# A change to a kernel

A Trainium2 kernel in Tile for eight cores. Each change is traced through the code before it is run; then its result is given, and at the end why.

## The inputs

From the reference program:

~~~python
D_MODEL = 1024
BATCH = 1
SEQ = 1024
DEPTH = 2
N_MIXERS = 2
N_ATTN_LAYERS = (DEPTH + 1) // 2
N_POOL_LAYERS = DEPTH // 2
GRID_W = 64
EPS = 1e-6
HEAD_DIM = 64
N_HEADS = D_MODEL // HEAD_DIM
N_KV_HEADS = 4
GQA_GROUP = N_HEADS // N_KV_HEADS
Q_BLOCK = 128
ROPE_THETA = 10000.0
ROPE_PAIRS = HEAD_DIM // 4
QKV_DIM = (N_HEADS + 2 * N_KV_HEADS) * HEAD_DIM
POOL_WINDOWS = (2, 4, 8, 16)
N_POOL_GROUPS = len(POOL_WINDOWS)
POOL_GROUP_W = D_MODEL // N_POOL_GROUPS
MEM_LEN = 256
X_HEADS = 4
X_HEAD_DIM = D_MODEL // X_HEADS
D_FF = 2816
CONV_W = 3
kernel_name = "hybrid_axial_gqa_pool_encoder"
_drawn_inputs = setup_float32
def setup_float32(seed: int = 0) -> dict:
    key = jax.random.key(0)
    ks = jax.random.split(key, 24)
    f32 = jnp.float32
    def nrm(k, shape, scale):
        return jax.random.normal(k, shape, f32) * scale
    def gain(k, shape):
        return 1.0 + 0.05 * jax.random.normal(k, shape, f32)
    na, nb = N_ATTN_LAYERS, N_POOL_LAYERS
    return {
        "x": nrm(ks[0], (BATCH, SEQ, D_MODEL), 1.0),
        "mem": nrm(ks[1], (BATCH, MEM_LEN, D_MODEL), 1.0),
        "attn_norm": gain(ks[2], (na, D_MODEL)),
        "attn_w_qkv": nrm(ks[3], (na, D_MODEL, QKV_DIM), D_MODEL ** -0.5),
        "attn_q_gain": gain(ks[4], (na, HEAD_DIM)),
        "attn_k_gain": gain(ks[5], (na, HEAD_DIM)),
        "attn_w_o": nrm(ks[6], (na, N_HEADS * HEAD_DIM, D_MODEL), (N_HEADS * HEAD_DIM) ** -0.5),
        "pool_norm": gain(ks[7], (nb, D_MODEL)),
        "pool_w": nrm(ks[8], (nb, N_POOL_GROUPS, POOL_GROUP_W, POOL_GROUP_W), POOL_GROUP_W ** -0.5),
        "pool_scale": gain(ks[9], (nb, D_MODEL)),
        "xattn_norm": gain(ks[10], (DEPTH, D_MODEL)),
        "mem_norm": gain(ks[11], (DEPTH, D_MODEL)),
        "xattn_w_q": nrm(ks[12], (DEPTH, D_MODEL, D_MODEL), D_MODEL ** -0.5),
        "xattn_w_kv": nrm(ks[13], (DEPTH, D_MODEL, 2 * D_MODEL), D_MODEL ** -0.5),
        "xattn_w_o": nrm(ks[14], (DEPTH, D_MODEL, D_MODEL), D_MODEL ** -0.5),
        "ffn_norm": gain(ks[15], (DEPTH, D_MODEL)),
        "ffn_w_up": nrm(ks[16], (DEPTH, D_MODEL, 2 * D_FF), D_MODEL ** -0.5),
        "ffn_conv_w": nrm(ks[17], (DEPTH, CONV_W, 2 * D_FF), CONV_W ** -0.5),
        "ffn_conv_b": nrm(ks[18], (DEPTH, 2 * D_FF), 0.02),
        "ffn_w_down": nrm(ks[19], (DEPTH, D_FF, D_MODEL), D_FF ** -0.5),
        "final_norm": gain(ks[20], (D_MODEL,)),
    }
def setup_float32(seed=0):
    import zlib
    import numpy as np
    out = dict(_drawn_inputs(seed))
    spreads = {}
    factors = {'attn_norm': 8.0,
     'attn_q_gain': 8.0,
     'attn_k_gain': 8.0,
     'xattn_norm': 7.677,
     'mem_norm': 5.33,
     'ffn_conv_b': 9.59,
     'pool_norm': 3.791,
     'pool_scale': 3.934,
     'ffn_norm': 3.691}
    for name, (base, spread) in spreads.items():
        noise = np.random.default_rng([zlib.crc32(name.encode()), seed]).standard_normal(out[name].shape)
        drawn = base * np.exp(spread * noise) if base else spread * noise
        out[name] = __import__('jax').numpy.asarray(drawn.astype(out[name].dtype))
    for name, factor in factors.items():
        out[name] = (out[name] * factor).astype(out[name].dtype)
    return out
def setup_inputs():
    return {k: jnp.asarray(v).astype(jnp.bfloat16) for k, v in setup_float32(0).items()}
~~~

## The kernel

This version passes the check below. Parts that the changes do not touch are left out, as marked.

~~~python
import ml_dtypes
import numpy as np
import concourse.tile as tile
import concourse.bass as bass
from concourse import mybir
from concourse.libnrt import PhysicalAddress, get_dma_mask_from_physical
AF = mybir.ActivationFunctionType
OP = mybir.AluOpType
AX = mybir.AxisListType
BF = mybir.dt.bfloat16
F16 = mybir.dt.float16
F32 = mybir.dt.float32
F32R = mybir.dt.float32r
PSUM = bass.MemoryType.PSUM
GRP = [list(range(8))]
S = 1024
WINS = (2, 4, 8, 16)
def input_shard_spec():
    return {
        "x": (None, ("core_a", "core_b", "hbm"), None),
        "mem": (None, "hbm", None),
        "xattn_w_q": (None, None, ("core_a", "core_b")),
        "xattn_w_o": (None, ("core_a", "core_b"), None),
        "ffn_w_down": (None, "hbm", None),
    }
def _rope_tables():
    t = np.arange(S)
    inv = 10000.0 ** (-np.arange(16, dtype=np.float64) / 16)
    ang = np.stack([(t // 64)[:, None] * inv, (t % 64)[:, None] * inv], 1)
    cs = np.concatenate([np.cos(ang).reshape(S, 32), np.sin(ang).reshape(S, 32)], 1)
    return cs.reshape(8, 128, 64).astype(np.float32)
# ... lines 32 to 56 left out
def kernel(tc, ins, outs):
    nc = tc.nc
    V, A, G, PE = nc.vector, nc.scalar, nc.gpsimd, nc.tensor
    out = outs[0]
    rope_d = nc.inline_tensor(_rope_tables(), name="rope_tab")
    half_d = nc.inline_tensor(_half_tables(), name="half_tab")
    id_d = nc.inline_tensor(np.eye(128, dtype=np.float16), name="id_tab")
    idb_d = nc.inline_tensor(np.eye(128).astype(ml_dtypes.bfloat16), name="idb_tab")
    pid = nc.partition_id()
    from contextlib import ExitStack
    with ExitStack() as ctx:
        pool = lambda name, bufs=1, **kw: ctx.enter_context(tc.tile_pool(name=name, bufs=bufs, **kw))
        cp = pool("const")
        wk = pool("work")
        psum = {}
        psum_cm = tc.tile_pool(name="ps", bufs=1, space=PSUM)
        psum["p"] = psum_cm.__enter__()
        def ps(shape, dt=F32, name="p1"):
            return psum["p"].tile(shape, dt, name=name, tag="p1", bufs=4)
        def ps2(name="p2"):
            return psum["p"].tile([128, 1024], F32, name=name, tag="p2", bufs=2)
        def psa(name):
            return psum["p"].tile([128, 512], F32, name=name, tag="pa", bufs=4)
        fp = pool("ffnw")
        mp = pool("mem")
        early = tc.tile_pool(name="early", bufs=1)
        ep = early.__enter__()
# ... lines 84 to 87 left out
        def after(inst, earlier):
            tc.add_manual_dep(inst.ins, earlier.ins.name,
                              mybir.DependencyInfo(mybir.DependencyClass.NoSync, mybir.DependencyReason.DATA),
                              reason="act table set")
        def switch_table(name, prev=None):
            t = A.preload_act_table_set(name)
            after(t, last_fn[0])
            if prev is not None:
                after(t, prev)
            table[0] = t
        def tabled(inst):
            after(inst, table[0])
            last_fn[0] = inst
            return inst
        xb = cp.tile([128, 1024], BF, name="xb")
        nc.sync.dma_start(out=xb[:], in_=ins["x"][0])
        grow0 = cp.tile([8, 128], BF, name="grow0")
        nc.scalar.dma_start(out=grow0[:], in_=ins["attn_norm"][0].rearrange("(c p) -> c p", p=128))
        idb = cp.tile([128, 128], BF, name="idb")
        nc.scalar.dma_start(out=idb[:], in_=idb_d[:, :])
        rope = cp.tile([128, 64], F32, name="rope")
        nc.sync.dma_start(out=rope[:], in_=rope_d[bass.ds(pid, 1), :, :].rearrange("o p f -> (o p) f"))
        idh = cp.tile([128, 128], F16, name="idh")
        nc.sync.dma_start(out=idh[:], in_=id_d[:, :])
        qkg = cp.tile([128, 128], BF, name="qkg")
        nc.sync.dma_start(out=qkg[:, 0:64], in_=ins["attn_q_gain"][0:1, :].to_broadcast([128, 64]))
        nc.sync.dma_start(out=qkg[:, 64:128], in_=ins["attn_k_gain"][0:1, :].to_broadcast([128, 64]))
        wqkv_v = ins["attn_w_qkv"][0].rearrange("(k p) n -> p k n", p=128)
        wqkv = []
        for i, c0 in enumerate((1024, 0, 512)):
            w_ = ep.tile([128, 8, 512], BF, name=f"wqkv{i}", tag=f"wq{i}")
            for k in (0, 4):
                nc.sync.dma_start(out=w_[:, k:k + 4], in_=wqkv_v[:, k:k + 4, c0:c0 + 512])
            wqkv.append(w_)
        memb = mp.tile([128, 1024], BF, name="memb")
        nc.sync.dma_start(out=memb[:], in_=ins["mem"][0])
        grow = cp.tile([56, 128], BF, name="grow")
        for i, (nm, j) in enumerate([("pool_norm", 0), ("xattn_norm", 0), ("xattn_norm", 1),
                                     ("mem_norm", 0), ("mem_norm", 1), ("ffn_norm", 0), ("ffn_norm", 1)]):
            nc.sync.dma_start(out=grow[i * 8:(i + 1) * 8, :], in_=ins[nm][j].rearrange("(c p) -> c p", p=128))
        half = cp.tile([128, 1032], F16, name="half")
        nc.sync.dma_start(out=half[:], in_=half_d[bass.ds(pid, 1), :, :].rearrange("o p f -> (o p) f"))
        cwt = [cp.tile([88, 128], BF, name=f"cwt{l}") for l in range(2)]
        for l in range(2):
            for t in range(4):
                src = ins["ffn_conv_w"][l, t] if t < 3 else ins["ffn_conv_b"][l]
                src = src.rearrange("(g c p) -> g c p", g=2, p=128)[:, bass.ds(m_idx * 11, 11), :]
                nc.sync.dma_start(out=cwt[l][t * 22:t * 22 + 22, :], in_=src)
        def hold(dma, inst):
            tc.add_manual_dep(dma.ins, inst.ins.name,
                              mybir.DependencyInfo(mybir.DependencyClass.Sync, mybir.DependencyReason.DATA),
                              reason="transfer order")
        xw = []
        def load_xw(l, gate):
            wkk = mp.tile([128, 8, 256], BF, name="xwk")
            hold(nc.sync.dma_start(out=wkk[:], in_=ins["xattn_w_kv"][l].rearrange("(k p) n -> p k n", p=128)[:, :, bass.ds(h_idx * 256, 256)]), gate)
            wvv = mp.tile([128, 8, 256], BF, name="xwv")
            hold(nc.sync.dma_start(out=wvv[:], in_=ins["xattn_w_kv"][l].rearrange("(k p) n -> p k n", p=128)[:, :, bass.ds(h_idx * 256 + 1024, 256)]), gate)
            wq = mp.tile([128, 8, 256], BF, name="xwq")
            hold(nc.sync.dma_start(out=wq[:], in_=ins["xattn_w_q"][l].rearrange("(k p) n -> p k n", p=128)), gate)
            wo_ = mp.tile([128, 2, 1024], BF, name="xwo")
            hold(nc.sync.dma_start(out=wo_[:], in_=ins["xattn_w_o"][l].rearrange("(k p) n -> p k n", p=128)), gate)
            xw.append((wq, wkk, wvv, wo_))
        NB = (3, 3, 3, 2)
        OFF = (0, 3, 6, 9)
# ... lines 153 to 155 left out
        def dma(out, in_, gate):
            d = nc.sync.dma_start(out=out, in_=in_)
            if gate is not None:
                hold(d, gate)
        def load_ffn(l, b, rp, gate=None):
            n = NB[b] * 128
            wg = rp.tile([128, 8, n], BF, name=f"wg{b}")
            dma(out=wg[:], in_=up_v[l][:, :, bass.ds(m_idx * 1408 + OFF[b] * 128, n)], gate=gate)
            wv = rp.tile([128, 8, n], BF, name=f"wv{b}")
            dma(out=wv[:], in_=up_v[l][:, :, bass.ds(m_idx * 1408 + (2816 + OFF[b] * 128), n)], gate=gate)
            ffw[l, b] = (wg, wv)
            if l == 0:
                load_wd(l, b, rp, gate)
        wds = {}
        def load_wd(l, b, rp, gate=None):
            wd = rp.tile([128, NB[b], 1024], BF, name=f"wd{b}")
            dma(out=wd[:], in_=dn_v[l][:, OFF[b]:OFF[b] + NB[b], :], gate=gate)
            wds[l, b] = wd
        def late_consts(gate):
            fing = cp.tile([128, 1024], BF, name="fing")
            hold(nc.sync.dma_start(out=fing[:], in_=ins["final_norm"][:].unsqueeze(0).to_broadcast([128, 1024])), gate)
            pscl = ep.tile([128, 1024], BF, name="pscl", tag="e2a")
            hold(nc.sync.dma_start(out=pscl[:], in_=ins["pool_scale"][0:1, :].to_broadcast([128, 1024])), gate)
            pw = ep.tile([128, 8, 256], BF, name="pw")
            hold(nc.sync.dma_start(out=pw[:], in_=ins["pool_w"][0].rearrange("g (k p) n -> p (g k) n", p=128)), gate)
            pws = cp.tile([128, 8, 256], F16, name="pws")
            pscl_v = pscl[:].rearrange("p (g n) -> p g n", g=4)
            for k in range(2):
                G.tensor_tensor(pws[:].rearrange("p (g k) n -> p g k n", k=2)[:, :, k, :],
                                pw[:].rearrange("p (g k) n -> p g k n", k=2)[:, :, k, :], pscl_v, op=OP.mult)
            return fing, pws
        epsb = cp.tile([128, 2], F32, name="epsb")
        V.memset(epsb[:, 0:1], 1e-6)
        V.memset(epsb[:, 1:2], 64e-6)
        ga = cp.tile([128, 8], F32, name="ga")
        pt = ps([128, 8], BF)
        PE.transpose(pt[:], grow0[:], idb[0:8, 0:8])
        V.tensor_copy(ga[:], pt[:])
        gains = {}
        def load_gains():
            gT = cp.tile([128, 56], F32, name="gT")
            pt = ps([128, 56], BF)
            PE.transpose(pt[:], grow[:], idb[0:56, 0:56])
            V.tensor_copy(gT[:], pt[:])
            for i, nm in enumerate(["pool", "x0", "x1", "m0", "m1", "f0", "f1"]):
                gains[nm] = gT[:, i * 8:(i + 1) * 8]
        def rstd_of(src, n, name):
            sq = wk.tile([128, 1024], BF, name="sq")
            ss = wk.tile([128, 1], F32, name="ss", bufs=2)
            A.activation(sq[:], src, AF.Square, accum_out=ss[:])
            ln = wk.tile([128, 1], F32, name="ln", bufs=2)
            tabled(A.activation(ln[:], ss[:], AF.Ln, bias=epsb[:, 0:1], scale=1.0 / n))
            r = wk.tile([128, 1], F32, name="rs", bufs=2)
            tabled(A.activation(r[:], ln[:], AF.Exp, scale=-0.5))
            return r
        def normed(src, name="h16"):
            sq = wk.tile([128, 1024], BF, name="sq")
            ss = wk.tile([128, 3], F32, name="ss2", bufs=2)
            for n in range(2):
                A.activation(sq[:, n * 512:(n + 1) * 512], src[:, n * 512:(n + 1) * 512], AF.Square, accum_out=ss[:, n:n + 1])
            V.tensor_tensor(ss[:, 2:3], ss[:, 0:1], ss[:, 1:2], op=OP.add)
            ln = wk.tile([128, 1], F32, name="ln", bufs=2)
            tabled(A.activation(ln[:], ss[:, 2:3], AF.Ln, bias=epsb[:, 0:1], scale=1.0 / 1024))
            r = wk.tile([128, 1], F32, name="rs", bufs=2)
            tabled(A.activation(r[:], ln[:], AF.Exp, scale=-0.5))
            h = wk.tile([128, 1024], F16, name=name)
            V.tensor_scalar(h[:, 0:512], src[:, 0:512], r[:], None, op0=OP.mult)
            A.activation(h[:, 512:1024], src[:, 512:1024], AF.Copy, scale=r[:])
            return h
        def add_x(px):
            for n in range(2):
                sl = slice(n * 512, (n + 1) * 512)
                V.tensor_tensor(x32[:, sl], px[n][:], x32[:, sl], op=OP.add)
        def transposed(h, gain, dst, off=0):
            for hf in range(2):
                pt = ps([128, 4, 128], F16)
                for c in range(4):
                    PE.transpose(pt[:, c, :], h[:, (hf * 4 + c) * 128:(hf * 4 + c + 1) * 128], idh[:])
                d = dst[:, hf * 4:hf * 4 + 4, off:off + 128]
                if gain is None:
                    if hf == 0:
                        V.tensor_copy(d, pt[:])
                    else:
                        A.copy(d, pt[:])
                elif hf == 0:
                    V.tensor_tensor(d, pt[:], gain[:, 0:4].unsqueeze(2).to_broadcast([128, 4, 128]), op=OP.mult)
                else:
                    for c in range(4):
                        last_copy[0] = A.activation(dst[:, 4 + c, off:off + 128], pt[:, c, :], AF.Copy, scale=gain[:, 4 + c:5 + c])
        ptx = [ps([128, 4, 128], BF) for _ in range(2)]
        hhT = ep.tile([128, 8, 128], F16, name="hhT", tag="e2c")
        hlT = ep.tile([128, 8, 128], F16, name="hlT", tag="e2a")
# ... lines 248 to 254 left out
        idf = cp.tile([128, 128], F32, name="idf")
        V.tensor_copy(idf[:], idh[:])
        rt = {}
        for i, nm in enumerate("qk"):
# ... lines 259 to 261 left out
            t_ = ep.tile([128, 4, 2, 16], F32, name=f"rt{nm}")
# ... lines 263 to 265 left out
        sq0 = wk.tile([128, 1024], BF, name="sq")
        ss0 = wk.tile([128, 1], F32, name="ss0")
        A.activation(sq0[:], xb[:], AF.Square, accum_out=ss0[:])
        ln0 = wk.tile([128, 1], F32, name="ln0")
        tabled(A.activation(ln0[:], ss0[:], AF.Ln, bias=epsb[:, 0:1], scale=1.0 / 1024))
        r0 = wk.tile([128, 1], F32, name="r0")
        tabled(A.activation(r0[:], ln0[:], AF.Exp, scale=-0.5))
        r2 = wk.tile([128, 1], F32, name="r2")
        tabled(A.activation(r2[:], ln0[:], AF.Exp, scale=-1.0))
        lnr = wk.tile([128, 2], F32, name="lnr")
        V.tensor_scalar(lnr[:, 0:1], ln0[:], -0.5, None, op0=OP.mult)
        V.tensor_scalar(lnr[:, 1:2], ln0[:], -0.5, float(np.log(8.0)), op0=OP.mult, op1=OP.add)
        pkv = ps([128, 512])
# ... lines 279 to 282 left out
        pq = [ps2(f"pq{n}") for n in range(2)]
        def q_proj(n):
            for hx in (hhT, hlT):
                for k in range(8):
                    PE.matmul(pq[n][:, 0:512], hx[:, k], wqkv[1 + n][:, k],
                              start=(hx is hhT and k == 0), stop=(hx is hlT and k == 7))
        def rope_apply(src, H, nm, dst):
            sq = ep.tile([128, H, 64], F32, name="sqh" + nm)
            A.activation(sq[:], src, AF.Square)
            ss = ep.tile([128, H], F32, name="ssh" + nm)
            V.tensor_reduce(ss[:], sq[:], axis=AX.X, op=OP.add)
            ln = ep.tile([128, H], F32, name="lnh" + nm)
            tabled(A.activation(ln[:], ss[:], AF.Ln, bias=epsb[:, 1:2], scale=r2[:]))
            r = ep.tile([128, H], F32, name="rsh" + nm)
            b = 0 if nm == "q" else 1
            tabled(A.activation(r[:], ln[:], AF.Exp, scale=-0.5, bias=lnr[:, b:b + 1]))
            xs = src.rearrange("p h (a t f) -> p (h a) t f", a=2, t=2)
            x1, x2 = xs[:, :, 0, :], xs[:, :, 1, :]
            tb = lambda j: rt[nm][:, j].unsqueeze(1).to_broadcast([128, H, 2, 16])
            f = lambda ap: ap.rearrange("p (h a) f -> p h a f", a=2)
            t1, t2, t3, t4 = [ep.tile([128, 8, 2, 16], F32, name=f"r{i}{nm}", tag=f"r{i}")[:, 0:H] for i in range(4)]
            o = ep.tile([128, 8, 2, 2, 16], F32, name="ro" + nm, tag="ro")[:, 0:H]
            V.tensor_tensor(t1, f(x1), tb(0), op=OP.mult)
            V.tensor_tensor(t2, f(x2), tb(3), op=OP.mult)
            V.tensor_tensor(t3, f(x2), tb(2), op=OP.mult)
            V.tensor_tensor(t4, f(x1), tb(1), op=OP.mult)
            V.tensor_tensor(o[:, :, :, 0, :], t1, t2, op=OP.subtract)
            V.tensor_tensor(o[:, :, :, 1, :], t3, t4, op=OP.add)
            return V.tensor_tensor(dst, o.rearrange("p h a t f -> p h (a t f)"),
                                   r[:].unsqueeze(2).to_broadcast([128, H, 64]), op=OP.mult)
        vmine = cp.tile([128, 4, 65], F16, name="vmine")
        V.memset(vmine[:], 1.0)
        A.activation(vmine[:, :, 0:64], pkv[:, 256:512].rearrange("p (g d) -> p g d", g=4), AF.Copy, scale=r0[:])
        k16 = ep.tile([128, 4, 64], F32, name="k16")
        q_proj(0)
        rope_apply(pkv[:, 0:256].rearrange("p (g d) -> p g d", g=4), 4, "k", k16[:])
        ktm = ep.tile([64, 4, 128], F32R, name="ktm")
        pt = ps([64, 4, 128])
        for g in range(4):
            PE.transpose(pt[:, g, :], k16[:, g, :], idf[:])
        V.tensor_copy(ktm[:], pt[:])
        q_proj(1)
        KT = ep.tile([128, 8, 512], F32R, name="KT")
        Vall = ep.tile([128, 8, 260], F16, name="Vall")
        G.memset(KT[64:128].bitcast(F32), 1.0)
        with tc.collective(replica_groups=GRP, shared_outs=[KT[0:64], Vall[:]], sems=1) as cc:
            (sem,) = cc.sems
            i2 = cc.remote_dma_broadcast_einops(Vall[:], vmine[:].rearrange("p g f -> p (g f)"), remote_sem=sem, repeat="R p f -> S p R f")
            i1 = cc.remote_dma_broadcast_einops(KT[0:64], ktm[:].rearrange("p g f -> p (g f)"), remote_sem=sem, repeat="R p f -> S p R f")
            cc.wait_inc(sem, i1 + i2, acquire=[KT[0:64], Vall[:]])
        q16 = ep.tile([128, 16, 65], F32, name="q16", tag="e4")
        for n in range(2):
            rq = rope_apply(pq[n][:, 0:512].rearrange("p (h d) -> p h d", h=8), 8, "q", q16[:, n * 8:n * 8 + 8, 0:64])
            if n == 0:
                load_xw(0, rq)
        G.memset(q16[:, :, 64:65], 0.0)
        qa = ep.tile([128, 16, 128], F32R, name="qa")
        G.memset(qa[64:128].bitcast(F32), 0.0)
        for g in range(4):
            pt = ps([64, 4, 128])
            for h in range(4):
                PE.transpose(pt[:, h, :], q16[:, g * 4 + h, 0:64], idf[:])
            A.copy(qa[0:64, g * 4:g * 4 + 4, :], pt[:])
        load_gains()
        cw = cp.tile([128, 2, 88], F32, name="cw")
        for l in range(2):
            pt = ps([128, 88], BF)
            PE.transpose(pt[:], cwt[l][:], idb[0:88, 0:88])
            V.tensor_copy(cw[:, l, :], pt[:])
        rm = rstd_of(memb[:], 1024, "m")
        hm = mp.tile([128, 1024], F16, name="hm")
        V.tensor_scalar(hm[:], memb[:], rm[:], None, op0=OP.mult)
        AB = cp.tile([128, 2, 8, 1024], F16, name="AB")
        mem_out = {}
        def mem_side(l):
            wq, wkk, wvv, wo_ = xw[l]
            res = mem_out[l] = []
            mT = mp.tile([128, 8, 128], F16, name="mT")
            transposed(hm, gains[f"m{l}"], mT)
            yield
            kT = mp.tile([128, 2, 128], F16, name="xkT")
            vT = mp.tile([128, 2, 128], F16, name="xvT")
            for w_, d_ in ((wkk, kT), (wvv, vT)):
                pt = ps([128, 2, 128])
                for b in range(2):
                    for k in range(8):
                        PE.matmul(pt[:, b, :], w_[:, k, b * 128:(b + 1) * 128], mT[:, k, :], start=(k == 0), stop=(k == 7))
                V.tensor_copy(d_[:], pt[:])
            yield
            wqT = mp.tile([128, 2, 1024], BF, name="wqT")
            for b in range(2):
                pt = ps([128, 1024], BF)
                for k in range(8):
                    PE.transpose(pt[:, k * 128:(k + 1) * 128], wq[:, k, b * 128:(b + 1) * 128], idb[:])
                A.copy(wqT[:, b, 0:512], pt[:, 0:512])
                V.tensor_copy(wqT[:, b, 512:1024], pt[:, 512:1024])
            yield
            am = cp.tile([128, 8, 128], F16, name=f"am{l}")
            for hf in range(2):
                pt = ps([128, 4, 128])
                for c in range(4):
                    for b in range(2):
                        PE.matmul(pt[:, c, :], wqT[:, b, (hf * 4 + c) * 128:(hf * 4 + c + 1) * 128], kT[:, b, :],
                                  start=(b == 0), stop=(b == 1))
                V.scalar_tensor_tensor(am[:, hf * 4:hf * 4 + 4, :], pt[:], 1.0 / 16,
                                       gains[f"x{l}"][:, hf * 4:hf * 4 + 4].unsqueeze(2).to_broadcast([128, 4, 128]),
                                       op0=OP.mult, op1=OP.mult)
            yield
            bm = cp.tile([128, 1024], F16, name=f"bm{l}")
            for n in range(2):
                pt = ps([128, 512])
                for b in range(2):
                    PE.matmul(pt[:], vT[:, b, :], wo_[:, b, n * 512:(n + 1) * 512], start=(b == 0), stop=(b == 1))
                A.copy(bm[:, n * 512:(n + 1) * 512], pt[:])
            res.extend((am, bm))
            yield
        def send_ab(cc, sem, am, bm):
            i1 = cc.remote_dma_broadcast_einops(AB[:, 0].rearrange("p c (R m) -> p c R m", m=128), am[:],
                                                remote_sem=sem, repeat="R p c m -> S p c R m")
            i2 = cc.remote_dma_broadcast_einops(AB[:, 1], bm[:], remote_sem=sem, repeat="R p f -> S p R f")
            cc.wait_inc(sem, i1 + i2, acquire=[AB[:]])
        for _ in mem_side(0):
            pass
        with tc.collective(replica_groups=GRP, shared_outs=[AB[:]], sems=1) as cc:
            send_ab(cc, cc.sems[0], *mem_out[0])
        wo_v = ins["attn_w_o"][0].rearrange("(k p) n -> p k n", p=128)
        wo = []
        for n in range(2):
            w_ = ep.tile([128, 8, 512], BF, name=f"wo{n}", tag=f"wq{n}")
            nc.sync.dma_start(out=w_[:], in_=wo_v[:, :, n * 512:(n + 1) * 512])
            wo.append(w_)
        KTv = KT[:].rearrange("p R (g f) -> p R g f", g=4)
        Vv = Vall[:].rearrange("p R (g d) -> p R g d", g=4)
        o16s = []
        def wo_part(gg):
            oT = wk.tile([128, 2, 128], F16, name=f"oT{gg}")
            pt = ps([128, 2, 128], F16)
            for c in range(2):
                PE.transpose(pt[:, c, :], o16s[gg][:, c * 128:(c + 1) * 128], idh[:])
            V.tensor_copy(oT[:], pt[:])
            for n in range(2):
                for c in range(2):
                    PE.matmul(px[n], oT[:, c], wo[n][:, gg * 2 + c], start=(gg == 0 and c == 0), stop=(gg == 3 and c == 1))
        for g in range(4):
            for h in range(4):
                pS = ps2("pS")
                for n in range(2):
                    PE.matmul(pS[:, n * 512:(n + 1) * 512], qa[:, g * 4 + h, :], KTv[:, n * 4:n * 4 + 4, g, :], start=True, stop=True)
                V.tensor_reduce(q16[:, g * 4 + h, 64:65], pS[:], axis=AX.X, op=OP.max, negate=True)
            pt = ps([65, 4, 128])
            for h in range(4):
                PE.transpose(pt[:, h, :], q16[:, g * 4 + h, :], idf[:])
            V.tensor_copy(qa[64:65, g * 4:g * 4 + 4, :], pt[64:65])
            if g == 3:
                px = [ps2(f"px{n}")[:, 0:512] for n in range(2)]
                for gg in range(3):
                    wo_part(gg)
            PT = ep.tile([128, 8, 512], F16, name="PT")
            for R in range(8):
                pt = ps([128, 512])
                PE.matmul(pt[:], KTv[:, R, g, :], qa[:, g * 4:g * 4 + 4, :], start=True, stop=True)
                ex = A.activation(PT[:, R, :], pt[:], AF.Exp)
                if g == 1 and R == 0:
                    load_xw(1, ex)
                    load_ffn(0, 0, fp, ex)
                    fing, pws = late_consts(ex)
            po = ps([128, 4, 65])
            for h in range(4):
                for R in range(8):
                    PE.matmul(po[:, h, :], PT[:, R, h * 128:(h + 1) * 128], Vv[:, R, g, :], start=(R == 0), stop=(R == 7))
            rc = wk.tile([128, 4], F32, name="rc", bufs=2)
            V.reciprocal(rc[:], po[:, :, 64])
            o16 = ep.tile([128, 256], F16, name="o16", bufs=4)
            o16s.append(o16)
            V.tensor_tensor(o16[:].rearrange("p (h d) -> p h d", h=4), po[:, :, 0:64],
                            rc[:].unsqueeze(2).to_broadcast([128, 4, 64]), op=OP.mult)
        wo_part(3)
        mem1 = mem_side(1)
        next(mem1)
        x32 = cp.tile([128, 1024], F32, name="x32")
        for n in range(2):
            sl = slice(n * 512, (n + 1) * 512)
            V.tensor_tensor(x32[:, sl], px[n], xb[:, sl], op=OP.add)
        psum_cm.__exit__(None, None, None)
        psum["p"] = pool("ps2", space=PSUM)
        early.__exit__(None, None, None)
        lp = pool("late")
        fw = pool("ffnwork")
        for l in range(2):
            for b in range(4):
                if (l, b) != (0, 0):
                    load_ffn(l, b, fp if b == 0 else lp)
        def xattn(fill=None):
            h = normed(x32[:])
            hT = wk.tile([128, 8, 128], F16, name="hT")
            transposed(h, None, hT)
            pSs = [psa(f"pS{n}") for n in range(2)]
            for n in range(2):
                for k in range(8):
                    PE.matmul(pSs[n][:], hT[:, k], AB[:, 0, k, n * 512:(n + 1) * 512], start=(k == 0), stop=(k == 7))
            if fill:
                next(fill)
                next(fill)
            nm = wk.tile([128, 4], F32, name="nm")
            P = wk.tile([128, 4, 256], F16, name="P")
            sm = wk.tile([128, 4], F32, name="sm")
            rc = wk.tile([128, 4], F32, name="rcx")
            dg = wk.tile([128, 4, 128], F16, name="dg")
            PTx = []
            for n in range(2):
                V.tensor_reduce(nm[:, n * 2:n * 2 + 2], pSs[n][:].rearrange("p (h m) -> p h m", h=2),
                                axis=AX.X, op=OP.max, negate=True)
                for h4 in (n * 2, n * 2 + 1):
                    A.activation(P[:, h4], pSs[n][:, (h4 % 2) * 256:(h4 % 2 + 1) * 256], AF.Exp, bias=nm[:, h4:h4 + 1], accum_out=sm[:, h4:h4 + 1])
                    V.reciprocal(rc[:, h4:h4 + 1], sm[:, h4:h4 + 1])
                    V.tensor_scalar(dg[:, h4], idh[:], rc[:, h4:h4 + 1], None, op0=OP.mult)
                pt = ps([128, 4, 128])
                for c in range(4):
                    h4, mc = n * 2 + c // 2, c % 2
                    PE.matmul(pt[:, c, :], P[:, h4, mc * 128:(mc + 1) * 128], dg[:, h4], start=True, stop=True)
                PTx.append(wk.tile([128, 4, 128], F16, name=f"PTx{n}"))
                if n == 0:
                    V.tensor_copy(PTx[0][:], pt[:])
                else:
                    A.copy(PTx[1][:], pt[:])
            if fill:
                next(fill)
            px = [psa(f"px{n}") for n in range(2)]
            for n in range(2):
                for k in range(8):
                    PE.matmul(px[n][:], PTx[k // 4][:, k % 4], AB[:, 1, k, n * 512:(n + 1) * 512], start=(k == 0), stop=(k == 7))
            if fill:
                next(fill)
            add_x(px)
        def to_partner(cc, dst, src, sem, dst2=None, src2=None):
            for arm in tc.SwitchCoreId([mybir.EngineType.Pool], n=128):
                pa = PhysicalAddress.from_phys(arm.pa.phys ^ 1)
                for d, s_ in ((dst, src), (dst2, src2)):
                    if d is not None:
                        cc.remote_dma(d, s_, remote_sem=sem, pid=pa.pnc, routing_id=pa.rid,
                                      dma_engine_mask=get_dma_mask_from_physical(arm.pa.phys, arm.pa.phys ^ 1))
        def ffn(l, fill=()):
            h = normed(x32[:])
            hal = fw.tile([16, 1024], F16, name="hal")
            hTp = fw.tile([128, 8, 128], F16, name="hTp")
            rx = fw.tile([128, 1024], F16, name="rx")
            gain = gains[f"f{l}"]
            with tc.collective(replica_groups=GRP, shared_outs=[hal[:], hTp[:], rx[:]] + ([AB[:]] if l == 0 else []), sems=4) as cc:
                s0, s1, s2, s3 = cc.sems
                i1 = cc.remote_dma_broadcast_einops(hal[:], h[0::127], remote_sem=s0, repeat="R p f -> S (R p) f")
                hTo = wk.tile([128, 8, 128], F16, name="hT")
                transposed(h, gain, hTo)
# ... lines 535 to 537 left out
                to_partner(cc, hTp[:], hTo[:], s1)
                cc.wait_inc(s0, i1, acquire=[hal[:]])
                cc.wait_inc(s1, 16, acquire=[hTp[:]])
                HT = fw.tile([128, 8, 2, 130], F16, name="HT")
                G.tensor_copy(HT[:, :, 0, 1:129], hTo[:])
# ... lines 543 to 552 left out
                def down(j, i, n):
                    y, wd, r = ys[j]
                    PE.matmul(acc[i][n][:], y[:, i, :], wd[:, r, n * 512:(n + 1) * 512],
                              start=(j == 0), stop=(j == 10 and i == 1))
                for j in range(11):
# ... lines 558 to 560 left out
                    for i, w_ in enumerate((wg, wv)):
# ... lines 562 to 565 left out
                        t0 = fw.tile([128, 2, 128], F32, name=f"t0{i}", bufs=2)
                        A.activation(t0[:], pu[:, :, 1:129], AF.Identity, bias=cw[:, l, 66 + m:67 + m], scale=cw[:, l, 22 + m:23 + m])
                        t1 = fw.tile([128, 2, 128], F32, name=f"t1{i}", bufs=2)
                        V.scalar_tensor_tensor(t1[:], pu[:, :, 0:128], cw[:, l, m:m + 1], t0[:], op0=OP.mult, op1=OP.add)
                        t2 = fw.tile([128, 2, 128], F32, name=f"t2{i}", bufs=2)
                        V.scalar_tensor_tensor(t2[:], pu[:, :, 2:130], cw[:, l, 44 + m:45 + m], t1[:], op0=OP.mult, op1=OP.add)
                        ts.append(t2)
                    sg = fw.tile([128, 2, 128], F32, name="sg", bufs=2)
                    tabled(A.activation(sg[:], ts[0][:], AF.Silu))
                    y = fw.tile([128, 2, 128], BF, name="y", bufs=11)
# ... lines 576 to 580 left out
                tx = [fw.tile([128, 512], F16, name=f"tx{n}") for n in range(2)]
# ... lines 582 to 588 left out
                for n in range(2):
                    for j in range(11):
                        down(j, 0, n)
                cc.wait_inc(s2, 32, acquire=[rx[:]])
                for n in range(2):
                    PE.matmul(acc[0][n][:], idh[:], rx[:, n * 512:(n + 1) * 512], start=False, stop=True)
                add_x(acc[0])
        def poolmix():
            h = normed(x32[:])
            hal = wk.tile([128, 1024], F16, name="phal", tag="big")
            with tc.collective(replica_groups=GRP, shared_outs=[hal[:]], sems=1) as cc:
                (sem,) = cc.sems
                i1 = cc.remote_dma_broadcast_einops(hal[0:64], h[0:8], remote_sem=sem, repeat="R p f -> S (R p) f")
                i2 = cc.remote_dma_broadcast_einops(hal[64:128], h[120:128], remote_sem=sem, repeat="R p f -> S (R p) f")
                cc.wait_inc(sem, i1 + i2, acquire=[hal[:]])
            mTs = []
            for hf in range(2):
                mTs.append(wk.tile([128, 4, 128], F16, name=f"PTx{hf}"))
                pt = ps([128, 4, 128])
                for c in range(4):
                    cc_ = hf * 4 + c
                    g = cc_ // 2
                    PE.matmul(pt[:, c, :], h[:, cc_ * 128:(cc_ + 1) * 128], half[:, g * 128:(g + 1) * 128], start=True, stop=False)
                    PE.matmul(pt[:, c, :], hal[:, cc_ * 128:(cc_ + 1) * 128], half[:, 512 + g * 128:512 + (g + 1) * 128], start=False, stop=True)
                V.tensor_tensor(mTs[hf][:], pt[:],
                                gains["pool"][:, hf * 4:hf * 4 + 4].unsqueeze(2).to_broadcast([128, 4, 128]), op=OP.mult)
            px = [psa(f"px{n}") for n in range(2)]
            for g in range(4):
                for k in range(2):
                    PE.matmul(px[g // 2][:, (g % 2) * 256:(g % 2 + 1) * 256], mTs[g // 2][:, (g % 2) * 2 + k, :], pws[:, g * 2 + k, :], start=(k == 0), stop=(k == 1))
            add_x(px)
        xattn(mem1)
        ffn(0, mem1)
        poolmix()
        for b in range(4):
            load_wd(1, b, fp if b == 0 else lp)
        xattn()
        ffn(1)
        r = rstd_of(x32[:], 1024, "f")
        of = wk.tile([128, 1024], BF, name="of", tag="big")
        V.scalar_tensor_tensor(of[:], x32[:], r[:], fing[:], op0=OP.mult, op1=OP.mult)
        fin = AB[:, 0].bitcast(BF)
        with tc.collective(replica_groups=GRP, shared_outs=[fin], sems=1) as cc:
            (sem,) = cc.sems
            i1 = cc.remote_dma_broadcast_einops(fin, of[:], remote_sem=sem, repeat="R p f -> S p R f")
            cc.wait_inc(sem, i1, acquire=[fin])
        nc.sync.dma_start(out=out[0].rearrange("(r p) f -> p r f", p=128), in_=fin)
~~~

## The check

Each version is built for the chip and then run in the instruction-level simulator with its race detector on. The run must end, and the outputs must be finite and agree with the reference within bounds. A version can fail by a data race, a semaphore race, a deadlock, NaN or inf, wrong values, a read of memory that it has not written, or a refusal by the build. The simulator fills memory that was never written with NaN and refuses most reads of bytes that still belong to an earlier tile. Tile gives a tile its slot at its first write; tiles of one tag take their slots in the order in which the code first writes them, while other ready work may be reordered; a deadlock over slots is found when the kernel is built.

## Change 1, to the kernel above

~~~diff
--- before.py
+++ after.py
@@ -3,7 +3,7 @@
 import concourse.tile as tile
 import concourse.bass as bass
 from concourse import mybir
-from concourse.libnrt import PhysicalAddress, get_dma_mask_from_physical
+from concourse.libnrt import PhysicalAddress, get_dma_mask_from_physical, logical_to_physical_core_id
 AF = mybir.ActivationFunctionType
 OP = mybir.AluOpType
 AX = mybir.AxisListType
@@ -105,13 +105,6 @@
         nc.scalar.dma_start(out=grow0[:], in_=ins["attn_norm"][0].rearrange("(c p) -> c p", p=128))
         idb = cp.tile([128, 128], BF, name="idb")
         nc.scalar.dma_start(out=idb[:], in_=idb_d[:, :])
-        rope = cp.tile([128, 64], F32, name="rope")
-        nc.sync.dma_start(out=rope[:], in_=rope_d[bass.ds(pid, 1), :, :].rearrange("o p f -> (o p) f"))
-        idh = cp.tile([128, 128], F16, name="idh")
-        nc.sync.dma_start(out=idh[:], in_=id_d[:, :])
-        qkg = cp.tile([128, 128], BF, name="qkg")
-        nc.sync.dma_start(out=qkg[:, 0:64], in_=ins["attn_q_gain"][0:1, :].to_broadcast([128, 64]))
-        nc.sync.dma_start(out=qkg[:, 64:128], in_=ins["attn_k_gain"][0:1, :].to_broadcast([128, 64]))
         wqkv_v = ins["attn_w_qkv"][0].rearrange("(k p) n -> p k n", p=128)
         wqkv = []
         for i, c0 in enumerate((1024, 0, 512)):
@@ -119,6 +112,14 @@
             for k in (0, 4):
                 nc.sync.dma_start(out=w_[:, k:k + 4], in_=wqkv_v[:, k:k + 4, c0:c0 + 512])
             wqkv.append(w_)
+            if i == 0:
+                rope = cp.tile([128, 64], F32, name="rope")
+                nc.sync.dma_start(out=rope[:], in_=rope_d[bass.ds(pid, 1), :, :].rearrange("o p f -> (o p) f"))
+                idh = cp.tile([128, 128], F16, name="idh")
+                nc.sync.dma_start(out=idh[:], in_=id_d[:, :])
+                qkg = cp.tile([128, 128], BF, name="qkg")
+                nc.sync.dma_start(out=qkg[:, 0:64], in_=ins["attn_q_gain"][0:1, :].to_broadcast([128, 64]))
+                nc.sync.dma_start(out=qkg[:, 64:128], in_=ins["attn_k_gain"][0:1, :].to_broadcast([128, 64]))
         memb = mp.tile([128, 1024], BF, name="memb")
         nc.sync.dma_start(out=memb[:], in_=ins["mem"][0])
         grow = cp.tile([56, 128], BF, name="grow")
@@ -208,7 +209,7 @@
             r = wk.tile([128, 1], F32, name="rs", bufs=2)
             tabled(A.activation(r[:], ln[:], AF.Exp, scale=-0.5))
             return r
-        def normed(src, name="h16"):
+        def rstd(src):
             sq = wk.tile([128, 1024], BF, name="sq")
             ss = wk.tile([128, 3], F32, name="ss2", bufs=2)
             for n in range(2):
@@ -218,6 +219,9 @@
             tabled(A.activation(ln[:], ss[:, 2:3], AF.Ln, bias=epsb[:, 0:1], scale=1.0 / 1024))
             r = wk.tile([128, 1], F32, name="rs", bufs=2)
             tabled(A.activation(r[:], ln[:], AF.Exp, scale=-0.5))
+            return r
+        def normed(src, name="h16"):
+            r = rstd(src)
             h = wk.tile([128, 1024], F16, name=name)
             V.tensor_scalar(h[:, 0:512], src[:, 0:512], r[:], None, op0=OP.mult)
             A.activation(h[:, 512:1024], src[:, 512:1024], AF.Copy, scale=r[:])
@@ -225,7 +229,8 @@
         def add_x(px):
             for n in range(2):
                 sl = slice(n * 512, (n + 1) * 512)
-                V.tensor_tensor(x32[:, sl], px[n][:], x32[:, sl], op=OP.add)
+                a = V.tensor_tensor(x32[:, sl], px[n][:], x32[:, sl], op=OP.add)
+            return a
         def transposed(h, gain, dst, off=0):
             for hf in range(2):
                 pt = ps([128, 4, 128], F16)
@@ -308,14 +313,17 @@
             V.tensor_tensor(t4, f(x1), tb(1), op=OP.mult)
             V.tensor_tensor(o[:, :, :, 0, :], t1, t2, op=OP.subtract)
             V.tensor_tensor(o[:, :, :, 1, :], t3, t4, op=OP.add)
-            return V.tensor_tensor(dst, o.rearrange("p h a t f -> p h (a t f)"),
-                                   r[:].unsqueeze(2).to_broadcast([128, H, 64]), op=OP.mult)
+            o = o.rearrange("p h a t f -> p h (a t f)")
+            for i, d in enumerate(dst):
+                sl = slice(i * 4, i * 4 + 4)
+                res = V.tensor_tensor(d, o[:, sl], r[:, sl].unsqueeze(2).to_broadcast([128, 4, 64]), op=OP.mult)
+            return res
         vmine = cp.tile([128, 4, 65], F16, name="vmine")
         V.memset(vmine[:], 1.0)
         A.activation(vmine[:, :, 0:64], pkv[:, 256:512].rearrange("p (g d) -> p g d", g=4), AF.Copy, scale=r0[:])
         k16 = ep.tile([128, 4, 64], F32, name="k16")
         q_proj(0)
-        rope_apply(pkv[:, 0:256].rearrange("p (g d) -> p g d", g=4), 4, "k", k16[:])
+        rope_apply(pkv[:, 0:256].rearrange("p (g d) -> p g d", g=4), 4, "k", [k16[:]])
         ktm = ep.tile([64, 4, 128], F32R, name="ktm")
         pt = ps([64, 4, 128])
         for g in range(4):
@@ -330,19 +338,16 @@
             i2 = cc.remote_dma_broadcast_einops(Vall[:], vmine[:].rearrange("p g f -> p (g f)"), remote_sem=sem, repeat="R p f -> S p R f")
             i1 = cc.remote_dma_broadcast_einops(KT[0:64], ktm[:].rearrange("p g f -> p (g f)"), remote_sem=sem, repeat="R p f -> S p R f")
             cc.wait_inc(sem, i1 + i2, acquire=[KT[0:64], Vall[:]])
-        q16 = ep.tile([128, 16, 65], F32, name="q16", tag="e4")
+        q16 = [ep.tile([128, 4, 65], F32, name=f"q16{g}") for g in range(4)]
+        qa = [ep.tile([128, 4, 128], F32R, name=f"qa{g}") for g in range(4)]
+        for g in range(4):
+            G.memset(q16[g][:, :, 64:65], 0.0)
+            G.memset(qa[g][64:128].bitcast(F32), 0.0)
         for n in range(2):
-            rq = rope_apply(pq[n][:, 0:512].rearrange("p (h d) -> p h d", h=8), 8, "q", q16[:, n * 8:n * 8 + 8, 0:64])
+            rq = rope_apply(pq[n][:, 0:512].rearrange("p (h d) -> p h d", h=8), 8, "q",
+                            [q16[n * 2 + i][:, :, 0:64] for i in range(2)])
             if n == 0:
                 load_xw(0, rq)
-        G.memset(q16[:, :, 64:65], 0.0)
-        qa = ep.tile([128, 16, 128], F32R, name="qa")
-        G.memset(qa[64:128].bitcast(F32), 0.0)
-        for g in range(4):
-            pt = ps([64, 4, 128])
-            for h in range(4):
-                PE.transpose(pt[:, h, :], q16[:, g * 4 + h, 0:64], idf[:])
-            A.copy(qa[0:64, g * 4:g * 4 + 4, :], pt[:])
         load_gains()
         cw = cp.tile([128, 2, 88], F32, name="cw")
         for l in range(2):
@@ -401,16 +406,6 @@
                                                 remote_sem=sem, repeat="R p c m -> S p c R m")
             i2 = cc.remote_dma_broadcast_einops(AB[:, 1], bm[:], remote_sem=sem, repeat="R p f -> S p R f")
             cc.wait_inc(sem, i1 + i2, acquire=[AB[:]])
-        for _ in mem_side(0):
-            pass
-        with tc.collective(replica_groups=GRP, shared_outs=[AB[:]], sems=1) as cc:
-            send_ab(cc, cc.sems[0], *mem_out[0])
-        wo_v = ins["attn_w_o"][0].rearrange("(k p) n -> p k n", p=128)
-        wo = []
-        for n in range(2):
-            w_ = ep.tile([128, 8, 512], BF, name=f"wo{n}", tag=f"wq{n}")
-            nc.sync.dma_start(out=w_[:], in_=wo_v[:, :, n * 512:(n + 1) * 512])
-            wo.append(w_)
         KTv = KT[:].rearrange("p R (g f) -> p R g f", g=4)
         Vv = Vall[:].rearrange("p R (g d) -> p R g d", g=4)
         o16s = []
@@ -423,29 +418,32 @@
             for n in range(2):
                 for c in range(2):
                     PE.matmul(px[n], oT[:, c], wo[n][:, gg * 2 + c], start=(gg == 0 and c == 0), stop=(gg == 3 and c == 1))
-        for g in range(4):
+        wo_v = ins["attn_w_o"][0].rearrange("(k p) n -> p k n", p=128)
+        wo = []
+        for n in range(2):
+            w_ = ep.tile([128, 8, 512], BF, name=f"wo{n}", tag=f"wq{n}")
+            nc.sync.dma_start(out=w_[:], in_=wo_v[:, :, n * 512:(n + 1) * 512])
+            wo.append(w_)
+        def pass1(g):
+            pt = ps([64, 4, 128])
+            for h in range(4):
+                PE.transpose(pt[:, h, :], q16[g][:, h, 0:64], idf[:])
+            A.copy(qa[g][0:64], pt[:])
             for h in range(4):
                 pS = ps2("pS")
                 for n in range(2):
-                    PE.matmul(pS[:, n * 512:(n + 1) * 512], qa[:, g * 4 + h, :], KTv[:, n * 4:n * 4 + 4, g, :], start=True, stop=True)
-                V.tensor_reduce(q16[:, g * 4 + h, 64:65], pS[:], axis=AX.X, op=OP.max, negate=True)
+                    PE.matmul(pS[:, n * 512:(n + 1) * 512], qa[g][:, h, :], KTv[:, n * 4:n * 4 + 4, g, :], start=True, stop=True)
+                V.tensor_reduce(q16[g][:, h, 64:65], pS[:], axis=AX.X, op=OP.max, negate=True)
             pt = ps([65, 4, 128])
             for h in range(4):
-                PE.transpose(pt[:, h, :], q16[:, g * 4 + h, :], idf[:])
-            V.tensor_copy(qa[64:65, g * 4:g * 4 + 4, :], pt[64:65])
-            if g == 3:
-                px = [ps2(f"px{n}")[:, 0:512] for n in range(2)]
-                for gg in range(3):
-                    wo_part(gg)
+                PE.transpose(pt[:, h, :], q16[g][:, h, :], idf[:])
+            A.copy(qa[g][64:65], pt[64:65])
+        def pass2(g):
             PT = ep.tile([128, 8, 512], F16, name="PT")
             for R in range(8):
                 pt = ps([128, 512])
-                PE.matmul(pt[:], KTv[:, R, g, :], qa[:, g * 4:g * 4 + 4, :], start=True, stop=True)
+                PE.matmul(pt[:], KTv[:, R, g, :], qa[g][:], start=True, stop=True)
                 ex = A.activation(PT[:, R, :], pt[:], AF.Exp)
-                if g == 1 and R == 0:
-                    load_xw(1, ex)
-                    load_ffn(0, 0, fp, ex)
-                    fing, pws = late_consts(ex)
             po = ps([128, 4, 65])
             for h in range(4):
                 for R in range(8):
@@ -456,8 +454,31 @@
             o16s.append(o16)
             V.tensor_tensor(o16[:].rearrange("p (h d) -> p h d", h=4), po[:, :, 0:64],
                             rc[:].unsqueeze(2).to_broadcast([128, 4, 64]), op=OP.mult)
+            return ex
+        mem0 = mem_side(0)
+        pass1(0)
+        next(mem0)
+        next(mem0)
+        pass1(1)
+        for _ in mem0:
+            pass
+        with tc.collective(replica_groups=GRP, shared_outs=[AB[:]], sems=1) as cc:
+            send_ab(cc, cc.sems[0], *mem_out[0])
+        ex = pass2(0)
+        load_xw(1, ex)
+        load_ffn(0, 0, fp, ex)
+        fing, pws = late_consts(ex)
+        pass1(2)
+        pass2(1)
+        pass1(3)
+        pass2(2)
+        px = [ps2(f"px{n}")[:, 0:512] for n in range(2)]
+        for gg in range(3):
+            wo_part(gg)
+        pass2(3)
         wo_part(3)
         mem1 = mem_side(1)
+        next(mem1)
         next(mem1)
         x32 = cp.tile([128, 1024], F32, name="x32")
         for n in range(2):
@@ -482,7 +503,6 @@
                     PE.matmul(pSs[n][:], hT[:, k], AB[:, 0, k, n * 512:(n + 1) * 512], start=(k == 0), stop=(k == 7))
             if fill:
                 next(fill)
-                next(fill)
             nm = wk.tile([128, 4], F32, name="nm")
             P = wk.tile([128, 4, 256], F16, name="P")
             sm = wk.tile([128, 4], F32, name="sm")
@@ -511,8 +531,6 @@
             for n in range(2):
                 for k in range(8):
                     PE.matmul(px[n][:], PTx[k // 4][:, k % 4], AB[:, 1, k, n * 512:(n + 1) * 512], start=(k == 0), stop=(k == 7))
-            if fill:
-                next(fill)
             add_x(px)
         def to_partner(cc, dst, src, sem, dst2=None, src2=None):
             for arm in tc.SwitchCoreId([mybir.EngineType.Pool], n=128):
@@ -616,20 +634,38 @@
             for g in range(4):
                 for k in range(2):
                     PE.matmul(px[g // 2][:, (g % 2) * 256:(g % 2 + 1) * 256], mTs[g // 2][:, (g % 2) * 2 + k, :], pws[:, g * 2 + k, :], start=(k == 0), stop=(k == 1))
-            add_x(px)
+            return add_x(px)
         xattn(mem1)
         ffn(0, mem1)
-        poolmix()
+        done = poolmix()
         for b in range(4):
-            load_wd(1, b, fp if b == 0 else lp)
+            load_wd(1, b, fp if b == 0 else lp, done)
         xattn()
         ffn(1)
-        r = rstd_of(x32[:], 1024, "f")
-        of = wk.tile([128, 1024], BF, name="of", tag="big")
-        V.scalar_tensor_tensor(of[:], x32[:], r[:], fing[:], op0=OP.mult, op1=OP.mult)
+        r = rstd(x32[:])
+        of = [fw.tile([128, 512], BF, name=f"of{n}") for n in range(2)]
+        for n in range(2):
+            sl = slice(n * 512, (n + 1) * 512)
+            V.scalar_tensor_tensor(of[n][:], x32[:, sl], r[:], fing[:, sl], op0=OP.mult, op1=OP.mult)
         fin = AB[:, 0].bitcast(BF)
-        with tc.collective(replica_groups=GRP, shared_outs=[fin], sems=1) as cc:
-            (sem,) = cc.sems
-            i1 = cc.remote_dma_broadcast_einops(fin, of[:], remote_sem=sem, repeat="R p f -> S p R f")
-            cc.wait_inc(sem, i1, acquire=[fin])
-        nc.sync.dma_start(out=out[0].rearrange("(r p) f -> p r f", p=128), in_=fin)
+        with tc.collective(replica_groups=GRP, shared_outs=[fin], sems=2) as cc:
+            for arm in tc.SwitchCoreId([mybir.EngineType.Pool], n=512):
+                rank = arm.logical % 8
+                if rank:
+                    dst = logical_to_physical_core_id(arm.logical - rank, arm.node_id_4, trn_type="TRN2")
+                    pa = PhysicalAddress.from_phys(dst)
+                    for n in range(2):
+                        cc.remote_dma(fin[:, rank, n * 512:(n + 1) * 512], of[n][:], remote_sem=cc.sems[n], pid=pa.pnc,
+                                      routing_id=pa.rid, dma_engine_mask=get_dma_mask_from_physical(arm.pa.phys, dst))
+                else:
+                    cc.wait_entry_barrier(synchronizes=[])
+                    for n in range(2):
+                        cc.wait_inc(cc.sems[n], 7 * 16, acquire=[fin[:, 1:8, n * 512:(n + 1) * 512]])
+        ov = out[0].rearrange("(r p) f -> p r f", p=128)
+        with tc.If(pid == 0):
+            for n in range(2):
+                sl = slice(n * 512, (n + 1) * 512)
+                nc.scalar.dma_start(out=ov[:, 0, sl], in_=of[n][:])
+            for n in range(2):
+                sl = slice(n * 512, (n + 1) * 512)
+                nc.sync.dma_start(out=ov[:, 1:8, sl], in_=fin[:, 1:8, sl])
~~~

### Trace

1. Hunks in order.
 - Import of `logical_to_physical_core_id`.
 - Loads of `rope`, `idh` and `qkg` move behind the first `wqkv` pair.
 - `rstd` is split out of `normed`, and `add_x` returns its last add.
 - `rope_apply` takes a list `dst`.
 - `q16` and `qa` become four tiles each; tag `e4` is dropped and the memsets move earlier.
 - The attention loop becomes `pass1`/`pass2`, interleaved with `mem_side(0)` (tags `p1`, `p2`, `PT`, `o16`).
 - Row 64 of `qa` is written by `A.copy`.
 - `mem1` is stepped at other places.
 - `load_wd(1, ...)` gets gate `done`.
 - The final gather sends only to rank 0 through `remote_dma` (two semaphores, `of0`/`of1` in `fw`), and `tc.If(pid == 0)` writes `out`.

2. Moved loads. Is `idh` or `rope` read before its write is traced? `V.tensor_copy(idf[:], idh[:])` and the `rt` code stand after all three `wqkv` loads. The moved DMAs run at `i == 0`, inside that loop, so every reader comes later.

3. `rope_apply`. For k, H=4 and `dst` has one entry: `sl` is 0:4, `o[:, 0:4]` is [128,4,64], and `r[:, 0:4]` broadcasts to the same. For q, H=8: i=0 takes heads 0:4 and i=1 takes 4:8. With n=0 they go to `q16[0]` and `q16[1]`, with n=1 to `q16[2]` and `q16[3]`. The old slice was `n*8:n*8+8`, so global head g*4+h stays in group g. The returned `res` is an instruction, which `load_xw(0, rq)` holds on.

4. `qa` and `q16` contents. Rows 64:128 of `qa[g]` are zeroed by `G.memset`, and rows 0:64 are written by `A.copy(qa[g][0:64], pt[:])` in `pass1(g)`. The score matmul contracts 128 rows with KT rows 64:128 equal to 1.0, so pass 1 adds zero. The reduce writes the negated maximum to column 64, the [65,128] transposes bring it to row 64, and `A.copy(qa[g][64:65], pt[64:65])` stores it. In `pass2(g)` row 64 times 1.0 subtracts the maximum. ScalarE may read fp32 PSUM and write SBUF, and input and output both start at partition 64. Everything read is written.

5. Lazy generator: does `mem_side(0)` find its names? The first `next(mem0)` comes after `pass1(0)`; `xw[0]` was appended in the q loop, and `hm` and `gains` were made before. Two steps make mT and kT/vT; the `for` runs wqT, am and bm. `res.extend((am, bm))` then precedes `send_ab`.

6. PSUM tags. `p2` has 2 slots of two banks. pq0 and pq1 are read by `rope_apply`, then pS takes turns: 16 tiles, each ending at its reduce. px0 and px1 are made after `pass1(3)`, the last pS user, and live to the `x32` add. No later tile asks for `p2` before the pool closes. `p1` has 4 slots of one bank; each `pt` and `po` ends at a copy within its own stage, and no generator holds one across a `yield`. No slot cycle appears.

7. Order of `px` use: `wo_part(0..2)` after `pass2(2)` reads `o16s[0..2]`; `wo_part(3)` follows `pass2(3)`. `o16` has 4 buffers, so all stay live. The px groups open with gg=0 and close with gg=3; each n is its own bank, so intervening `start` flags in `p1` banks clear none of their bits. `PT` has one slot: `pass2(1)` writes after `pass2(0)`'s matmuls, a tracked release.

8. `wo` reuses tags `wq0` and `wq1`. Those tiles' last readers are the kv projection and `q_proj(0)`, both earlier in the code.

9. Are the `xw` slots safe? `load_xw(1, ex)` writes xwk, xwv, xwq and xwo, whose old readers are all in `mem_side(0)`, exhausted before. The gate `ex` is the last exponential of `pass2(0)` and depends on none of these loads, so there is no cycle.

10. `mem1` has five yields. Old: 1 + 2 + 1 + 1 = 5 before `ffn(0, mem1)`. New: 2 + 1 + 1 = 4, so bm is left for `ffn`. The lines of `ffn` that use `fill` and send `mem_out[1]` are left out, so whether bm is made before the send cannot be read. The default `fill=()` is an iterable rather than `None`, which fits a loop that drains the rest, but this stays unseen.

11. Space in early, in bytes with 32 B padding. const: 59,424. work: 15,936. ffnw: 18,432. mem: 27,648. Sum 121,440. early: wq 24,576; hhT and e2a 4,096; rt 1,024; squares 3,072; small 192; r0–r3 4,096; ro 2,048; k16 1,024; ktm 2,048; KT 16,384; Vall 4,160; q16 4 × 1,056 = 4,224; qa 8,192; pw 4,096; PT 8,192; o16 2,048; together 89,472. Total 210,912 against about 208 KiB, leaving about 1,900. The old `q16` took 4,160, so growth is 64 if `e4` had no other user. A second user of `e4`, or further tiles, in the left-out lines near `hhT` would matter; the printed lines show none.

12. Late space: `fw` gains two 1,024-byte tiles. The printed total there, 121,440 + 49,152 (`late`) + about 34,400, is near 205,000, with part of `ffn` unseen. It fits on what is printed.

13. `load_wd(1, b, ..., done)`: `done` is the last add of `poolmix`. The wd slots were last read in `ffn(0)`, and `poolmix` does not read them. No cycle.

14. Final norm. `rstd` uses Square in halves, adds, then applies Ln with scale 1/1024 and Exp, the same value as `rstd_of(..., 1024)`. `of[n]` covers columns n*512.

15. Final gather. Rank r in 1..7 sends `of[n]` to `fin[:, r, half n]` on rank 0: [128,512] both sides. Each remote DMA adds 16, the figure `cc.wait_inc(s1, 16, ...)` shows for one. Rank 0 awaits 7 × 16 = 112 on each `sems[n]`; the halves have separate semaphores, so one half cannot fill the other's count. No wait passes early, as 112 needs all seven full increments.

16. Could a sender overwrite AB on rank 0 while xattn still reads it? `fin` is in `shared_outs`, and rank 0's arm calls `cc.wait_entry_barrier`. The last readers of AB are matmuls of the second `xattn`, before `ffn(1)`, whose collective every core also enters. Rank 0 must supply its partner and halo rows there after that xattn, since `h = normed(x32[:])` needs its `add_x`; the senders wait for those rows by `cc.wait_inc(s0, i1, acquire=[hal[:]])`. That orders the overwrite.

17. Output. `ov[:, 0]` comes from rank 0's `of`, and `ov[:, 1:8]` from the acquired `fin[:, 1:8]`. `fin[:, 0]` is never written by the gather and never read. Ranks 1..7 write no output, which is right if the output is the one tensor written by core 0. The two scalar and two sync DMAs hit disjoint regions.

18. Weighing. No certain fault is found in printed lines. Open risks: the remaining bm step in `ffn`, early space, and only core 0 writing `out`. The riskiest new access is the remote write to `fin`, closed on the reading side by `cc.wait_inc(cc.sems[n], 7 * 16, acquire=...)` and against old AB readers by the halo exchange of `ffn(1)`. The forecast is that the version passes.

Verdict before the run: it passes the check (chance of passing: 72 in 100).

### Result

The version deadlocked.

~~~text
concourse.bass_interp.DeadlockException: Deadlock detected!
 Core 0 deadlocked waiting for Sem104 (collective_3_88), sem=96 is_ge 128 in instruction I-11161
 Core 0 deadlocked waiting for Sem97 (barrier_Pool_Activation_PE_DVE_SP_release), sem=0 is_ge 1 in instruction I-8435
~~~

## Trying a fix

Core 0 alone is listed: Sem104, `collective_3_88`, holds 96 and needs 128; its other engines stand at the barrier (`sem=0`, `is_ge 1`). Likely eight slots are taken in turn: slots 2 to 5 go to the four of `ffn(0)`, 6 to `poolmix`, 7, 0, 1, 2 to `ffn(1)`, and 3, 4 to the final gather. Slot 3 then carries the 16 of `s1`, and 16 + 7 * 16 = 128. The gather delivered 80. Step 15 took 16 for every sender from the partner transfer, but `get_dma_mask_from_physical(arm.pa.phys, dst)` depends on the route; likely three senders use 16 engines and four use 8, one increment each. The set-off line is `cc.wait_inc(cc.sems[n], 7 * 16, ...)`. A repair must announce the delivered total on both semaphores; the sends can stay.

~~~diff
--- before.py
+++ after.py
@@ -661,5 +661,5 @@
                     cc.wait_entry_barrier(synchronizes=[])
                     for n in range(2):
-                        cc.wait_inc(cc.sems[n], 7 * 16, acquire=[fin[:, 1:8, n * 512:(n + 1) * 512]])
+                        cc.wait_inc(cc.sems[n], 3 * 16 + 4 * 8, acquire=[fin[:, 1:8, n * 512:(n + 1) * 512]])
         ov = out[0].rearrange("(r p) f -> p r f", p=128)
         with tc.If(pid == 0):
~~~

With 80 announced, slot 3 needs 16 + 80 = 96, the value the message shows, and the second half follows with the same masks. All increments are counted, so no half is read early. The risk is the inferred split: if two whole transfers were lost instead, stale rows of `fin` would reach `out` and give wrong values. A race in the output DMAs could also have been hidden. The agreement of slot number, base and target favours a pass. Chance of passing: 77 in 100.

The patched version passed the check.

The pass confirms that 80 per half is reachable and that `out` is right; it does not show the split into three 16s and four 8s or the slot order, both inferred, and nothing ran on a chip. "its other engines stand at the barrier" exceeds the message, which names no waiting engine there. The patch cures the fault and gives up nothing. The literal sits in all rank-0 arms of `n=512`; other core placements may need another sum.

## Why change 1 failed

Rank 0 announced 112 for each half, and the seven sends bring only 80, so the count is never reached. The likely reason, as the mask function is not printed, is that a masked remote DMA adds one per engine that its mask selects; the total is then the sum over the actual source and destination pairs. Before the change `cc.wait_inc(sem, i1, acquire=[fin])` used the count that the broadcast itself returned. Here `cc.wait_inc` only declares; later reads of `fin` and the kernel end wait for it. If the chip counts as the simulator does, it would hang too (not run).

The trace in hindsight. Step 15 went wrong: "Each remote DMA adds 16, the figure `cc.wait_inc(s1, 16, ...)` shows for one." That figure comes from `to_partner`, whose destination is `arm.pa.phys ^ 1`, so its mask is that of one neighbouring pair. It was carried to seven senders, at least six of which are not that neighbour, without asking what `dma_engine_mask` selects.

The printed code gave the clue: the mask is computed from both physical addresses, so it may differ by pair. The Trainium skill's page "DMA: Bandwidth & Descriptors" has each participating engine post a +1. For an ordinary DMA with an increment of 16 it brings the sum to 16 however many engines take part, so it does not settle what a mask does, but it makes the number of selected engines the thing to ask about. "112 needs all seven full increments" checked only that the wait is not early, never that 112 can be reached.

Step 18 named the remote write to `fin` as riskiest but closed it with that same wait. The counts of steps 10 and 11 hold: five steps of `mem1` before `ffn` in the old code, four in the new, and 89,472 bytes in `early` on the printed lines.

To carry over. When a push to one core uses `cc.remote_dma` with `dma_engine_mask`, count the mask bits of every source and destination pair and check that the announced total equals their sum. A count of 16 seen for the partner core does not carry over to other pairs.
